# A change to a kernel

A Trainium2 kernel in raw Bass. Each change is traced through the code before it is run; then its result is given, and at the end why.

## The inputs

From the reference program:

~~~python
D_MODEL = 1024
BATCH = 1
SEQ = 512
DEPTH = 1
D_MIX = 2 * D_MODEL
D_POOL = D_MIX // 2
D_MLSTM = D_MIX - D_POOL
POOL_WINDOWS = (2, 4, 8, 16)
N_POOL_GROUPS = len(POOL_WINDOWS)
POOL_GROUP_DIM = D_POOL // N_POOL_GROUPS
N_HEADS = 4
HEAD_DIM = D_MLSTM // N_HEADS
QKV_BLOCK = 4
N_QKV_BLOCKS = D_MLSTM // QKV_BLOCK
CONV_WIDTH = 5
CHUNK = 128
N_DIRS = 2
EPS = 1e-6
NEG_INF = -1e30
DEPTH_2 = 2
N_MIXERS = 2
HEAD_DIM_2 = 64
ROPE_THETA = 10000.0
NORM_EPS = 1e-6
NSA_HEADS = 16
NSA_KV_HEADS = 4
CMP_LEN = 32
CMP_STRIDE = 16
CMP_HIDDEN = 256
SLC_LEN = 64
SLC_TOPK = 16
WIN_LEN = 512
FORCE_BONUS = 1e4
SLC_Q_CHUNK = 16
NSA_IN_DIM = NSA_HEADS * HEAD_DIM_2 + 6 * NSA_KV_HEADS * HEAD_DIM_2 + 3 * NSA_HEADS
SWA_HEADS = 16
SWA_KV_HEADS = 2
SWA_WINDOW = 128
SWA_IN_DIM = SWA_HEADS * HEAD_DIM_2 + 2 * SWA_KV_HEADS * HEAD_DIM_2
Q_BLOCK = 128
D_FF = 2816
CONV_WIDTH_2 = 3
N_A = (DEPTH_2 + 1) // 2
N_B = DEPTH_2 // 2
_drawn_inputs = setup_inputs
def setup_inputs(seed=0):
    out = dict(first_inputs(seed))
    for name, value in second_inputs(seed + 1).items():
        if name != "x":
            out[name + "_2"] = value
    return out
def setup_inputs(seed=0):
    import zlib
    import numpy as np
    out = dict(_drawn_inputs(seed))
    spreads = {}
    factors = {'conv_b': 3.187,
     'nsa_cmp_pe_2': 6.799,
     'nsa_gate_b_2': 3.787,
     'swa_b_qkv_2': 2.982,
     'swa_sinks_2': 59.28,
     'swa_b_o_2': 23.921,
     'ffn_conv_b_2': 3.977,
     'norm_mix_2': 6.056,
     'norm_ffn_2': 2.712,
     'norm_final_2': 7.768}
    for name, (base, spread) in spreads.items():
        noise = np.random.default_rng([zlib.crc32(name.encode()), seed]).standard_normal(out[name].shape)
        drawn = base * np.exp(spread * noise) if base else spread * noise
        out[name] = __import__('jax').numpy.asarray(drawn.astype(out[name].dtype))
    for name, factor in factors.items():
        out[name] = (out[name] * factor).astype(out[name].dtype)
    return out
~~~

## The kernel

This version passes the check below. Parts that the changes do not touch are left out, as marked.

~~~python
from contextlib import ExitStack
import numpy as np
import concourse.bass as bass
from concourse import mybir
F32 = mybir.dt.float32
F32R = mybir.dt.float32r
BF16 = mybir.dt.bfloat16
ALU = mybir.AluOpType
ACT = mybir.ActivationFunctionType
AX = mybir.AxisListType
P = 128
S = 512
NT = S // P
D = 1024
KT = D // P
EPS = 1e-6
HEADS = 4
HD = 256
WINDOWS = (2, 4, 8, 16)
TAPS = 5
UPAD = 2
US = S + 2 * UPAD
HQ = 16
DH = 64
NG = 4
CMP = 31
CP = 32
CLEN = 32
FF = 2816
FT = FF // P
FTAPS = 3
RAW = 4
SPL = 2
STAGES = [("in", 32), ("wo_pool", 8), ("wo_m", 8), ("nsa", 21), ("nsa_o", 8), ("gu0", 2 * FT),
# ... lines 35 to 40 left out
NW = _w
RING = {"in": [0, 1, 2, 3, 4, 5, 6], "gu0": [0, 1, 2, 3, 4, 5], "gu1": [0, 1, 2, 3, 4, 5], "swa": [0, 1, 2, 3, 4, 5]}
BANK, HELD, _last = [], [], {}
for _name, _n in STAGES:
    for _j in range(0 if _name.startswith("down") else _n):
# ... lines 46 to 48 left out
        _last[BANK[-1]] = len(BANK) - 1
def last_in_bank(bank, stage, n):
    return max((T0[stage] + j for j in range(n) if BANK[T0[stage] + j] == bank), default=-1)
XST = [("in", 8), ("wo_pool", 8), ("wo_m", 8), ("nsa", 8), ("nsa_o", 8), ("gu0", 8), ("down0", FT),
# ... lines 53 to 64 left out
NCOL = _c
NROW = 64
POOL_TILES = [(2,), (3,), (4, 5), (6, 7)]
NSA_UNITS = [(c, 1 if i >= 2 else 2, m, i) for i in range(NT) for c in range(0, 8, 1 if i >= 2 else 2) for m in range(2)]
SWA_UNITS = [(c, 2, 0, i) for i in range(NT) for c in range(0, 8, 2)]
def key_tiles(i, swa):
    return range(max(i - 1, 0), i + 1) if swa else range(i + 1)
OUT_DVE = 5
OUT_ORDER = [(0, "dve"), (5, "pool"), (1, "dve"), (2, "dve"), (6, "pool"), (3, "dve"), (4, "dve"), (7, "pool")]
class Steps:
    def __init__(self, eng, sem):
        self.eng, self.sem, self.n, self.off = eng, sem, 0, 0
    def mark(self, ins):
        ins.then_inc(self.sem, 1)
        self.n += 1
        return self.n
    def wait(self, n=None):
        self.eng.wait_ge(self.sem, self.off + (self.n if n is None else n))
def build(nc, a):
    with ExitStack() as ctx:
        def sb(name, shape, dt=F32):
            return ctx.enter_context(nc.sbuf_tensor("sb_" + name, shape, dt))
        def sem(name):
            return ctx.enter_context(nc.semaphore(name))
        R = sb("resid", [P, KT, S])
        XH = sb("x_hi", [P, KT, S], F32R)
        XL = sb("x_lo", [P, KT, S], F32R)
        raw = sb("raw", [P, RAW, KT, P])
        WH = sb("w_hi", [P, SPL, KT, P], F32R)
        WL = sb("w_lo", [P, SPL, KT, P], F32R)
        cols = sb("cols", [P, NCOL])
        rows = sb("rows", [P, NROW])
        ident = sb("ident", [P, P])
        ones = sb("ones", [P, P])
        identb = sb("identb", [P, P], BF16)
        masks = sb("masks", [P, 3, P], BF16)
        cmask = sb("cmask", [P, NT, P], BF16)
        rstd = sb("rstd", [P, S])
        small = sb("small", [P, 160])
        PS = ctx.enter_context(nc.psum_tensor("ps", [P, 8, S], F32))
        NA = 30712
        arena = sb("arena", [P, NA])
        def col(name, k=0):
            return cols[:, COLS[name] + k:COLS[name] + k + 1]
        def carve(at, *shape):
            n = int(np.prod(shape))
            v = arena[:, at:at + n]
            if len(shape) == 2:
                v = v.rearrange("p (a b) -> p a b", b=shape[1])
            if len(shape) == 3:
                v = v.rearrange("p (a b c) -> p a b c", b=shape[1], c=shape[2])
            if len(shape) == 4:
                v = v.rearrange("p (a b c d) -> p a b c d", b=shape[1], c=shape[2], d=shape[3])
            return v
# ... lines 119 to 121 left out
        U = carve(o_u, KT, US)
        H = carve(o_u, NT, 1024)
        MZ = carve(o_mz, KT, S)
        px = [carve(o_mz + 544 * i, 544) for i in range(3)]
        C = carve(o_c, KT, S)
# ... lines 127 to 129 left out
        poolw = carve(o_v, 16, P)
        invc = carve(o_v + 2048, 4, S)
        BD = [carve(o_b + 1024 * i, KT, 32, 4) for i in range(3)]
        wgm = carve(o_b + 3072, 24, 16)
        PW = [carve(o_b, 1280), carve(o_b + 1280, 1280)]
        WD = carve(o_b + 2560, 2, NT, P)
        WE = carve(o_b + 3584, 2, S)
        NM = carve(o_nm, S)
        ACOL = carve(o_nm + S, 8, DH)
        wqkv = carve(o_b + 4480 - 32, 3, KT, 4)
        bdm = carve(o_b + 4544, 32)
        place_w = carve(o_nm, P)
        wg = carve(o_mz + 2048, 96, 16)
        masks32, cmask32 = carve(o_q, 3, P), carve(o_q + 384, NT, P)
# ... lines 144 to 146 left out
        SQ, RMS = carve(0, 2, S), carve(1024, S)
# ... lines 148 to 150 left out
        QN = carve(o + 2048, KT, S)
        KC, VC = carve(o + 6144, 2, S), carve(o + 7168, 2, S)
        KS, KW = carve(o + 8192, 2, S), carve(o + 9216, 2, S)
        VS, VW = carve(o + 10240, NT, NG, 65), carve(o + 11280, NT, NG, 65)
        VN = 96
# ... lines 156 to 159 left out
        OA = carve(o1, NT, 8, 2, DH)
        XB = [carve(o1 + 8192 + 2048 * i, 16, NG, CP) for i in range(2)]
        PE_ = carve(o1 + 8192, 2, 2, S)
        PT_ = carve(o1 + 10240, 2, 2, S)
        o2 = o1 + 12288
        CW2 = carve(o2, 2, 2, P)
        HID = [carve(o2 + 512 + 256 * i, 2, NG, CP) for i in range(2)]
        HIDR = carve(o2 + 1024, NG, 2, 2 * CP)
        BDK = carve(o2 + 1536, 2, P)
        BDV = carve(o2 + 1792, 2, 4, DH)
        RS1 = carve(o2 + 2304, S)
        TS, TM = carve(o2 + 3200, S), carve(o2 + 3712, S)
        GT = carve(o2 + 4224, NT, 48)
        SX = [carve(o1 + 8192 + 512 * i, HQ, CP) for i in range(2)]
        PTC = [carve(o1 + 10240 + 512 * i, 4, P) for i in range(2)]
        assert o2 + 4416 <= NA
        MID = carve(o, FT, S)
        AP_ = carve(o + 11264, 2, S + 2)
        CV = carve(o + 12292, 2, S)
        SA = carve(o + 13316, 2, S)
        TU = carve(o + 14340, 2, S)
        SQ6 = [CV[:, 0], CV[:, 1], SA[:, 0], SA[:, 1]]
        TB = KW
# ... lines 183 to 188 left out
        eps, warm = small[:, 120:121], small[:, 121:122]
        mv = sb("mv", [P, 16, 2])
        rv = sb("rv", [P, 16])
        mb = small[:, 92:108]
        dn = sb("dn", [P, 4])
        consts_in = sem("consts_in")
        x_in = [sem(f"x_in{k}") for k in range(KT)]
        cols_in = sem("cols_in")
        raw_in = [sem(f"raw_in{i}") for i in range(RAW)]
        zero_set = sem("zero_set")
        hi_made = sem("hi_made")
        tile_split = sem("tile_split")
        tile_used = sem("tile_used")
        freed = sem("freed")
        xh_ready, xl_ready = sem("xh_ready"), sem("xl_ready")
        sq_ready, sq_acc, sq_sum, std_ready = sem("sq_ready"), sem("sq_acc"), sem("sq_sum"), sem("std_ready")
        gains_ready, ms_ready = sem("gains_ready"), sem("ms_ready")
        rstd_ready = sem("rstd_ready")
        dve_step = sem("dve_step")
        act_step = sem("act_step")
        normed = sem("normed")
# ... lines 210 to 237 left out
        ff_conv, ff_silu, mid_ready, down_mm = sem("ff_conv"), sem("ff_silu"), sem("mid_ready"), sem("down_mm")
        out_ready, out_done = sem("out_ready"), sem("out_done")
        block = ctx.enter_context(nc.Block())
        def psum(bank, n=S):
            return PS[:, bank, 0:n]
        def xst(name):
            return X0[name]
        @block.sync
        def _(sp):
            for w in range(NW):
                if w >= RAW:
                    sp.wait_ge(tile_split, w - RAW + 1)
                sp.dma_start(raw[:, w % RAW], a["w"][w]).then_inc(raw_in[w % RAW], 16)
                if w == 0:
                    for k in range(KT):
                        sp.dma_start(R[:, k, :], a["x"][:, k, :]).then_inc(x_in[k], 16)
            for k, ready in OUT_ORDER:
                sp.wait_ge(*((out_d, k + 1) if ready == "dve" else (out_p, k - OUT_DVE + 1)))
                sp.dma_start(a["out"][:, k, :], R[:, k, :]).then_inc(out_done, 16)
            sp.wait_ge(out_done, 16 * KT)
        @block.gpsimd
        def _(pool):
            nc.gpsimd.memset(ones[:], 1.0).then_inc(zero_set, 1)
            nc.gpsimd.memset(eps, EPS).then_inc(zero_set, 1)
            for w in range(NW):
                pool.wait_ge(hi_made, w + 1)
                nc.gpsimd.tensor_tensor(WL[:, w % SPL], raw[:, w % RAW], WH[:, w % SPL].bitcast(F32), ALU.subtract
                                        ).then_inc(tile_split, 1)
                if w == W0["wo_m"] + 1:
                    for j in range(KT):
                        pool.wait_ge(yc_ready, j + 1)
                        pool.wait_ge(mz_ready, j + 1)
                        nc.gpsimd.tensor_tensor(MZ[:, j], C[:, j], MZ[:, j], ALU.mult).then_inc(ym_ready, 1)
            pool.wait_ge(rstd_ready, 7)
            for k in range(OUT_DVE, KT):
                pool.wait_ge(gained, k + 1)
                nc.gpsimd.tensor_tensor(R[:, k], R[:, k], rstd[:], ALU.mult).then_inc(out_p, 1)
        @block.scalar
        def _(act):
            step = Steps(act, act_step)
            act.dma_start(cols[:], a["cols"]).then_inc(cols_in, 16)
            def constants():
                for dst, name in ((wqkv, "wqkv"), (bdm, "bdm"), (poolw, "pool_w"),
                                  (invc, "invc"), (wg, "wg"), (ident[:], "ident"), (rows[:], "rows"),
                                  (masks32, "masks"), (cmask32, "cmask"),
                                  (place_w[0:16], "place")):
                    act.dma_start(dst, a[name]).then_inc(consts_in, 16)
            def high(w):
                if w >= NW:
                    return
                act.wait_ge(raw_in[w % RAW], 16 * (w // RAW + 1))
                if w >= SPL:
                    act.wait_ge(tile_used, w - SPL + 1)
                nc.scalar.copy(WH[:, w % SPL], raw[:, w % RAW]).then_inc(hi_made, 1)
            def square(q, k, ready=None):
                if ready:
                    act.wait_ge(*ready(k))
                if k == 0 and q:
                    act.wait_ge(rstd_ready, q)
                if k >= 3:
                    act.wait_ge(sq_acc, 7 * q + k - 2)
                nc.scalar.activation(SQ[:, k % 2] if k else RMS, R[:, k], ACT.Square).then_inc(sq_ready, 1)
            def times_gain(ready, gain, used=0):
                if used:
                    act.wait_ge(tile_used, used)
                for k in range(KT):
                    act.wait_ge(*ready(k))
                    nc.scalar.mul(XH[:, k], R[:, k], col(gain, k)).then_inc(xh_ready, 1)
            def root(q, bank=7):
                nc.scalar.activation(warm, eps, ACT.Sqrt)
                act.wait_ge(sq_sum, q + 1)
                nc.scalar.activation(RMS, psum(bank), ACT.Sqrt, scale=1.0 / D, bias=eps).then_inc(std_ready, 1)
            act.wait_ge(cols_in, 16)
            high(0)
            times_gain(lambda k: (x_in[k], 16), "g_in")
            high(1)
            for k in range(KT):
                square(0, k)
            act.wait_ge(zero_set, 2)
            constants()
            high(2)
            root(0)
            for j in range(1, 32):
                high(j + 2)
                if 8 <= j < 8 + KT:
                    act.wait_ge(conv_ready, j - 7)
                    nc.scalar.activation(C[:, j - 8], C[:, j - 8], ACT.Silu).then_inc(c_ready, 1)
                if 21 <= j < 21 + KT:
                    act.wait_ge(freed, j - 4)
                    nc.scalar.activation(SZ[:, j - 21], SZ[:, j - 21], ACT.Silu).then_inc(sz_ready, 1)
            for j in range(KT):
                act.wait_ge(freed, 25 + j)
                nc.scalar.activation(MZ[:, j], MZ[:, j], ACT.Silu).then_inc(mz_ready, 1)
            act.wait_ge(tile_used, W0["wo_pool"])
            for k in range(KT):
                act.wait_ge(yp_ready, k + 1)
                nc.scalar.copy(XH[:, k], SZ[:, k]).then_inc(xh_ready, 1)
            act.wait_ge(xl_ready, X0["wo_pool"] + KT)
            for j in range(KT):
                act.wait_ge(q_mm, 2 * j + 1)
                nc.scalar.copy(Q1[:, j], psum(2)).then_inc(q_out, 1)
                act.wait_ge(q_mm, 2 * j + 2)
                nc.scalar.copy(K1[:, j], psum(3)).then_inc(q_out, 1)
            act.wait_ge(gate_mm, 1)
            nc.scalar.activation(G16[0:16], PS[0:16, 7, :], ACT.Identity, bias=cols[0:16, COLS["b_gates"]:COLS["b_gates"] + 1]
# ... lines 343 to 355 left out
            def forward_out(h, i):
                n = NT * h + i
                act.wait_ge(den_ready, n + 1)
                nc.scalar.activation(H[:, i, HD * h:HD * (h + 1)], PS[:, 0, 0:HD], ACT.Copy, scale=dn[:, 2:3]
                                     ).then_inc(fwd_out, 1)
# ... lines 361 to 391 left out
            nc.scalar.activation(rv[:, 12:16], rv[:, 12:16], ACT.Sqrt).then_inc(hstd, 1)
            act.wait_ge(tile_used, W0["wo_m"])
            for k in range(KT):
                act.wait_ge(ym_ready, k + 1)
                nc.scalar.copy(XH[:, k], MZ[:, k]).then_inc(xh_ready, 1)
            act.wait_ge(xl_ready, X0["wo_m"] + KT)
            for dst, name in ((cs, "cos"), (sn, "sin"), (CW1[0], "cmp_w1k"), (CW1[1], "cmp_w1v"), (CW2, "cmp_w2")):
                act.dma_start(dst, a[name]).then_inc(consts_in, 16)
            act.wait_ge(rstd_ready, 1)
            act.wait_ge(gains_ready, 1)
            def two_squares(k):
                act.wait_ge(freed, T0["wo_m"] + k + 1)
                if k >= 2:
                    act.wait_ge(sq_acc, 7 + 2 * (k - 1))
                nc.scalar.activation(SQ[:, 0] if k else RMS, R[:, k], ACT.Square).then_inc(sq_ready, 1)
                nc.scalar.activation(SQ[:, 1] if k else rstd[:], R[:, k], ACT.Square, scale=col("g_out", k)
                                     ).then_inc(sq_ready, 1)
# ... lines 409 to 420 left out
            act.wait_ge(rstd_ready, 2)
            nc.scalar.activation(RMS, psum(7), ACT.Sqrt, scale=1.0 / D, bias=eps).then_inc(std_ready, 1)
            for j in range(4, 16):
                high(W0["nsa"] + j + 2)
# ... lines 425 to 432 left out
            def c_exp(i):
                act.wait_ge(cs_arg, i + 1)
                nc.scalar.activation(SX[i % 2], SX[i % 2], ACT.Exp).then_inc(cs_exp, 1)
            def c_tout(i):
                act.wait_ge(cs_t, i + 1)
                if i >= 2:
                    act.wait_ge(cs_o, 2 * (i - 1))
                nc.scalar.copy(PTC[i % 2], psum(6).rearrange("p (g t) -> p g t", g=NG)).then_inc(cs_tout, 1)
            def c_out(i):
                for gp in range(2):
                    act.wait_ge(cs_o, 2 * i + gp + 1)
                    nc.scalar.copy(OA[:, i, 4 * gp:4 * gp + 4].rearrange("p c a d -> p (c a d)"), psum(4 + gp)
                                   ).then_inc(cs_out, 1)
            def values_out(n):
                act.wait_ge(tok_t, n + 2)
                g = 2 * (n % 2)
                nc.scalar.copy((VS, VW)[n // 2][:, :, g:g + 2, 0:DH], psum(7).rearrange("p (t g d) -> p t g d", t=NT, d=DH)
                               ).then_inc(tok_out, 1)
# ... lines 451 to 469 left out
            def attention(units, v0, swa):
# ... lines 471 to 485 left out
                def evac(v):
                    c, pairs, m, i = units[v - v0]
                    n = P * pairs * len(key_tiles(i, swa))
                    act.wait_ge(pt_mm, v + 1)
                    if v >= 2:
                        act.wait_ge(o_mm, v - 1)
                    nc.scalar.copy(PT_[:, v % 2, 1, 0:n], psum(7, n)).then_inc(pt_a, 1)
                last = v0 + len(units)
                exps(v0)
                for v in range(v0, last):
                    if v + 1 < last:
                        exps(v + 1)
                    evac(v)
            def attention_out(stage, n0):
                act.wait_ge(tile_used, W0[stage])
                for c in range(KT):
                    act.wait_ge(oa_mm, n0 + c + 1)
                    nc.scalar.copy(XH[:, c], psum(2 + c % 6)).then_inc(xh_ready, 1)
            def residual_squares(stage, q):
                done = lambda k: (freed, T0[stage] + k + 1)
                for k in range(KT - 1):
                    high(W0[stage] + k + 2)
                    square(q, k, done)
            def ffn(layer, q):
# ... lines 510 to 514 left out
                def silu(f):
                    act.wait_ge(ff_conv, layer * FT + f + 1)
                    nc.scalar.activation(SA[:, f % 2], CV[:, f % 2], ACT.Silu).then_inc(ff_silu, 1)
# ... lines 518 to 524 left out
                def hidden_high(f):
                    act.wait_ge(mid_ready, layer * FT + f + 1)
                    nc.scalar.copy(XH[:, f % 4], MID[:, f]).then_inc(xh_ready, 1)
                act.wait_ge(tile_used, wd)
                for f in range(4):
                    hidden_high(f)
                for f in range(FT):
                    high(wd + f + 2)
                    if f + 4 < FT:
                        act.wait_ge(tile_used, wd + f + 1)
                        hidden_high(f + 4)
            attention(NSA_UNITS, 0, False)
# ... lines 537 to 539 left out
            ffn(0, 3)
            act.wait_ge(tile_used, W0["down0"] + FT - 1)
            for dst, name in ((cs, "cos"), (sn, "sin")):
                act.dma_start(dst, a[name]).then_inc(consts_in, 16)
            times_gain(lambda k: (down_added, k + 1), "g_mix1", W0["swa"])
            for k in range(KT):
# ... lines 546 to 548 left out
            def add_bias(j):
                act.wait_ge(freed, T0["swa"] + j + 1)
                b = TB[:, j % 2]
                bias = col("b_k") if j == 0 else col("b_q", j - 1) if j < 9 else col("b_v")
                nc.scalar.activation(b, b, ACT.Identity, bias=bias).then_inc(qb_ready, 1)
# ... lines 554 to 563 left out
            act.wait_ge(tok_t, 6)
            nc.scalar.copy(VS[:, :, 0:2, 0:DH], psum(7).rearrange("p (t g d) -> p t g d", t=NT, d=DH)).then_inc(tok_out, 1)
            attention(SWA_UNITS, len(NSA_UNITS), True)
            attention_out("swa_o", KT)
# ... lines 568 to 583 left out
        def _(dve):
            step = Steps(dve, dve_step)
            def split_rest(x, gain):
                for k in range(KT):
                    dve.wait_ge(xh_ready, X0[x] + k + 1)
                    nc.vector.scalar_tensor_tensor(XL[:, k], R[:, k], col(gain, k), XH[:, k].bitcast(F32),
                                                   ALU.mult, ALU.subtract).then_inc(xl_ready, 1)
            def add_square(q, k):
                dve.wait_ge(sq_ready, 8 * q + k + 1)
                if 7 * q + k > 1:
                    dve.wait_ge(sq_acc, 7 * q + k - 1)
                nc.vector.tensor_tensor(RMS, RMS, SQ[:, k % 2], ALU.add).then_inc(sq_acc, 1)
            def add_two_squares(k):
                for n, total in enumerate((RMS, rstd[:])):
                    dve.wait_ge(sq_ready, 8 + 2 * k + n + 1)
                    dve.wait_ge(sq_acc, 7 + max(2 * (k - 2) + n + 1, 0))
                    nc.vector.tensor_tensor(total, total, SQ[:, n], ALU.add).then_inc(sq_acc, 1)
            def inverse(q, out):
                dve.wait_ge(std_ready, q + 1)
                nc.vector.reciprocal(out, RMS).then_inc(rstd_ready, 1)
                dve.wait_ge(rstd_ready, q + 1)
            def product(stage, j):
                dve.wait_ge(tile_used, W0[stage] + j + 1)
                return BANK[T0[stage] + j]
            def lo(stage, k, src):
                dve.wait_ge(xh_ready, X0[stage] + k + 1)
                nc.vector.tensor_tensor(XL[:, k], src, XH[:, k].bitcast(F32), ALU.subtract).then_inc(xl_ready, 1)
            def add_residual(stage, bias=None, tiles=range(KT), behind=None):
                for k in tiles:
                    b = product(stage, k)
                    if bias:
                        ins = nc.vector.scalar_tensor_tensor(R[:, k], psum(b), col(bias, k), R[:, k], ALU.add, ALU.add)
                    else:
                        ins = nc.vector.tensor_tensor(R[:, k], psum(b), R[:, k], ALU.add)
                    ins.then_inc(freed, 1)
                    if behind and k >= 1:
                        behind(k - 1)
            def norm_tile(k, gain, by):
                nc.vector.scalar_tensor_tensor(R[:, k], R[:, k], col(gain, k), by, ALU.mult, ALU.mult).then_inc(normed, 1)
            dve.wait_ge(cols_in, 16)
            split_rest("in", "g_in")
            for k in range(1, KT):
                add_square(0, k)
            g2 = cols[:, COLS["g_mix0"]:COLS["g_mix0"] + KT]
            nc.vector.tensor_tensor(g2, g2, cols[:, COLS["g_out"]:COLS["g_out"] + KT], ALU.mult).then_inc(gains_ready, 1)
            inverse(0, rstd[:])
            step.mark(nc.vector.memset(U[:, :, 0:UPAD], 0.0))
            step.mark(nc.vector.memset(U[:, :, US - UPAD:US], 0.0))
            step.wait()
            def set_up(j):
                if j == 1:
                    dve.wait_ge(consts_in, 16 * 10)
                if 1 <= j <= 3:
                    nc.vector.tensor_tensor(
                        BD[j - 1], wqkv[:, j - 1].unsqueeze(2).broadcast_to([P, KT, 32, 4]),
                        bdm.unsqueeze(1).unsqueeze(3).broadcast_to([P, KT, 32, 4]), ALU.mult).then_inc(bd_ready, 1)
                if j == 4:
                    for dst, src in ((identb[:], ident[:]), (masks[:], masks32), (cmask[:], cmask32)):
# ... lines 642 to 659 left out
            for j in range(KT):
# ... lines 661 to 675 left out
                step.wait()
                nc.vector.tensor_tensor(pooled[:, j], dst[:, 0:S], x[:, 8:8 + S], ALU.subtract).then_inc(pooled_ready, 1)
            for j in range(KT):
                b = product("in", 16 + j)
# ... lines 680 to 712 left out
            step.wait()
            nc.vector.tensor_tensor(A[0:64], PS[0:64, 6, :], F[0:64], ALU.subtract).then_inc(a_ready, 1)
            dve.wait_ge(a_ready, 1)
            M = t
            step.mark(nc.vector.tensor_tensor_scan(M[0:32], one5[0:32], A[0:32], 0.0, ALU.mult, ALU.max))
            step.mark(nc.vector.tensor_tensor_scan(M[32:64, ::-1], one5[32:64, ::-1], A[32:64, ::-1], 0.0, ALU.mult, ALU.max))
            step.wait()
            nc.vector.tensor_scalar(NM[0:64], M[0:64], -1.0, None, ALU.mult).then_inc(nm_ready, 1)
            nc.vector.tensor_tensor(FM[0:64], F[0:64], M[0:64], ALU.add).then_inc(fm_ready, 1)
            add_residual("wo_pool", tiles=range(2))
# ... lines 723 to 726 left out
            def weights(h):
                for d in range(2):
                    dve.wait_ge(m_bc, 2 * h + d + 1)
                    nc.vector.tensor_tensor(WD[:, d], psum(6 + d).rearrange("p (j t) -> p j t", j=NT),
                                            masks[:, d].unsqueeze(1).broadcast_to([P, NT, P]), ALU.add).then_inc(wd_ready, 1)
                if h >= 1:
                    dve.wait_ge(num_mm, 8 * h)
# ... lines 734 to 770 left out
            def variance(h0, h1):
                nc.vector.tensor_scalar(rv[:, NT * h0:NT * h1], mv[:, NT * h0:NT * h1, 1], EPS, None, ALU.add
                                        ).then_inc(var_ready, 1)
# ... lines 774 to 788 left out
            def add_skip(j):
                dve.wait_ge(yt_mm, j + 1)
                dve.wait_ge(skip_ready, j + 1)
                nc.vector.scalar_tensor_tensor(C[:, j], psum(2 + j % 6), col("mh", j), C[:, j], ALU.mult, ALU.add
                                               ).then_inc(yc_ready, 1)
# ... lines 794 to 797 left out
            for n in range(12, 16):
                hh = H[:, n % NT, HD * (n // NT):HD * (n // NT + 1)]
                nc.vector.tensor_scalar(hh, hh, mv[:, n, 0:1], rv[:, n:n + 1], ALU.subtract, ALU.mult).then_inc(xhat_last, 1)
            add_skip(1)
            for j in range(2, KT):
# ... lines 803 to 806 left out
            def behind_wo_m(k):
                if k >= 1:
                    add_two_squares(k)
                if k == 1:
                    for kv in range(2):
                        step.mark(nc.vector.memset(XB[kv], 0.0))
                if k == 2:
                    step.mark(nc.vector.memset(BDV, 0.0))
                    step.mark(nc.vector.memset(VS[:, :, :, DH:DH + 1], 1.0))
                    step.mark(nc.vector.memset(VW[:, :, :, DH:DH + 1], 1.0))
                    step.mark(nc.vector.memset(v_pad, 0.0))
                    step.mark(nc.vector.memset(BDK, 0.0))
# ... lines 819 to 882 left out
            def tokens(j):
                b = product("nsa", 16 + j)
                if j >= 2:
                    dve.wait_ge(tok_t, j - 1)
                nc.vector.tensor_tensor((TS, TM)[j % 2], psum(b), rstd[:], ALU.mult).then_inc(freed, 1)
# ... lines 888 to 955 left out
            def attention(units, v0, swa):
                def maxima(v):
# ... lines 958 to 970 left out
                    dve.wait_ge(nmax, v + 1)
                    nc.vector.tensor_tensor(ske[:, v % 4, :, 0:pairs], low, sink, ALU.subtract).then_inc(qb_raw, 1)
                def evac(v):
                    c, pairs, m, i = units[v - v0]
                    n = P * pairs * len(key_tiles(i, swa))
                    dve.wait_ge(pt_mm, v + 1)
                    if v >= 2:
                        dve.wait_ge(o_mm, v - 1)
                    nc.vector.tensor_copy(PT_[:, v % 2, 0, 0:n], psum(6, n)).then_inc(pt_d, 1)
# ... lines 980 to 1012 left out
                for v in range(v0, last):
# ... lines 1014 to 1017 left out
                    output(v)
            def attention_out(stage, n0):
                for c in range(KT):
                    dve.wait_ge(oa_mm, n0 + c + 1)
                    lo(stage, c, psum(2 + c % 6))
            def ffn(layer):
# ... lines 1024 to 1028 left out
                def rest(f):
                    dve.wait_ge(xh_ready, X0[f"down{layer}"] + f + 1)
                    nc.vector.tensor_tensor(XL[:, f % 4], MID[:, f], XH[:, f % 4].bitcast(F32), ALU.subtract).then_inc(xl_ready, 1)
                def hidden(f):
                    b = f % 2
# ... lines 1034 to 1056 left out
                for k in range(KT):
                    if k < KT - 1:
                        dve.wait_ge(down_mm, (KT - 1) * layer + k + 1)
                    else:
                        dve.wait_ge(tile_used, W0[f"down{layer}"] + FT)
                    nc.vector.tensor_tensor(R[:, k], psum(k), R[:, k], ALU.add).then_inc(down_added, 1)
            attention(NSA_UNITS, 0, False)
# ... lines 1064 to 1075 left out
            step.mark(nc.vector.memset(VS[:, :, :, DH:DH + 1], 1.0))
            dve.wait_ge(consts_in, 16 * 17)
            t0 = T0["swa"]
            for j in range(10):
# ... lines 1080 to 1103 left out
        def _(pe):
            mm = nc.tensor.matmul
            def norm(q):
                pe.wait_ge(sq_acc, 7 * (q + 1))
                if q == 0:
                    pe.wait_ge(zero_set, 2)
                mm(psum(7), ones[:], RMS, start=True, stop=True).then_inc(sq_sum, 1)
            def two_norms():
                pe.wait_ge(sq_acc, 7 * 3)
                mm(psum(7), ones[:], RMS, start=True, stop=True).then_inc(sq_sum, 1)
                mm(psum(6), ones[:], rstd[:], start=True, stop=True).then_inc(sq_sum, 1)
            def wait_bank(t):
                if HELD[t] >= 0:
                    pe.wait_ge(freed, HELD[t] + 1)
            def channel_major(stage, j, n, xname=None):
                w, t = W0[stage] + j, T0[stage] + j
                x = X0[xname or stage]
                wait_bank(t)
                pe.wait_ge(tile_split, w + 1)
                s = w % SPL
                for k in range(KT):
                    if j == 0:
                        pe.wait_ge(xh_ready, x + k + 1)
                        pe.wait_ge(xl_ready, x + k + 1)
                    out = psum(BANK[t])
                    mm(out, WH[:, s, k], XH[:, k], start=(k == 0), stop=False)
                    mm(out, WH[:, s, k], XL[:, k], start=False, stop=False)
                    ins = mm(out, WL[:, s, k], XH[:, k], start=False, stop=(k == KT - 1))
                ins.then_inc(tile_used, 1)
            def linear(stage, n=KT, q=None):
                for j in range(n):
                    channel_major(stage, j, n)
                    if j == 1 and q is not None:
                        two_norms() if q == 2 else norm(q)
            def turn_values(n, src, ready, value, bank_free):
                pe.wait_ge(ready, value)
                if bank_free:
                    pe.wait_ge(tok_out, bank_free - 1)
                for i in range(NT):
                    ins = nc.tensor.transpose(PS[:, 7, P * i:P * (i + 1)], src[:, P * i:P * (i + 1)], ident[:])
                ins.then_inc(tok_t, 1)
            def head_scores(h):
                for j in range(NT):
                    if h >= 1:
                        pe.wait_ge(p_ready, 8 * (h - 1) + 2 * j + 2)
                    for e in range(2):
                        ins = mm(psum(2 + j), K1[:, 2 * h + e, P * j:P * (j + 1)], Q1[:, 2 * h + e], start=(e == 0), stop=(e == 1))
                    ins.then_inc(s_mm1, 1)
# ... lines 1152 to 1180 left out
            pe.wait_ge(g16, 1)
            mm(psum(6), place_w[0:16], G16[0:16], start=True, stop=True).then_inc(g_placed, 1)
            pe.wait_ge(q_out, 2 * KT)
            pe.wait_ge(vt_out, KT)
# ... lines 1185 to 1196 left out
            def maxima_rows(h):
                if h == 0:
                    pe.wait_ge(nm_ready, 1)
                    pe.wait_ge(acol_ready, 1)
                else:
                    pe.wait_ge(w_exp, 8 * h)
                    pe.wait_ge(wd_ready, 2 * h)
                for d in range(2):
                    q = slice(32 * d, 32 * d + 32)
                    mm(psum(6 + d), ident[q, 32 * d + h:32 * d + h + 1].broadcast_to([32, P]), NM[q], start=True, stop=True
                       ).then_inc(m_bc, 1)
            def numerators(h):
                pe.wait_ge(p_ready, 8 * (h + 1))
                for i in range(NT):
                    for d in range(2):
                        n = 8 * h + 2 * i + d
                        if n >= 2:
                            pe.wait_ge((fwd_out, bwd_out)[d], NT * h + i)
                        js = range(i + 1) if d == 0 else range(i, NT)
                        for j in js:
                            at = offs[d][j] + (P * (i - j) if d == 0 else P * i)
                            ins = mm(PS[:, n % 2, 0:257], PW[d][:, at:at + P], V1[:, j, h], start=(j == js[0]), stop=(j == js[-1]))
                        ins.then_inc(num_mm, 1)
# ... lines 1220 to 1241 left out
            pe.wait_ge(xb_ready, 32)
            pe.wait_ge(consts_in, 16 * 15)
            for kv in range(2):
                for ht in range(2):
# ... lines 1246 to 1274 left out
            def c_turn(i):
                pe.wait_ge(cs_norm, i + 1)
                if i >= 1:
                    pe.wait_ge(cs_tout, i)
                for n in range(4):
                    ins = nc.tensor.transpose(PS[:, 6, P * n:P * (n + 1)],
                                              SX[i % 2][:, 4 * n:4 * n + 4].rearrange("p r c -> p (r c)"), ident[:])
                ins.then_inc(cs_t, 1)
            def c_out(i):
                pe.wait_ge(cs_tout, i + 1)
                for n in range(4):
                    if i >= 1 and n % 2 == 0:
                        pe.wait_ge(cs_out, 2 * (i - 1) + n // 2 + 1)
                    ins = mm(PS[:, 4 + n // 2, 256 * (n % 2):256 * (n % 2) + 256], PTC[i % 2][:, n],
                             BDV[:, n // 2].rearrange("p r d -> p (r d)"), start=True, stop=True)
                    if n % 2 == 1:
                        ins.then_inc(cs_o, 1)
# ... lines 1292 to 1317 left out
            def attention(units, v0, swa):
                def score(v):
# ... lines 1320 to 1322 left out
                    K = KS[:, 0] if swa else (KS, KW)[m][:, c // 4]
# ... lines 1324 to 1335 left out
                def turn(v):
                    c, pairs, m, i = units[v - v0]
                    pe.wait_ge(p_exp, v + 1)
                    if v >= 1:
                        pe.wait_ge(pt_d, v)
                        pe.wait_ge(pt_a, v)
                    for hh in range(2):
                        for n in range(pairs * len(key_tiles(i, swa))):
                            ins = nc.tensor.transpose(PS[:, 6 + hh, P * n:P * (n + 1)], PE_[:, v % 2, hh, P * n:P * (n + 1)],
                                                      ident[:])
                    ins.then_inc(pt_mm, 1)
# ... lines 1347 to 1366 left out
                for v in range(v0, last):
# ... lines 1368 to 1371 left out
                    output(v)
            def attention_out(stage, n0, units):
                pe.wait_ge(o_done, units)
                for c in range(KT):
                    if c >= 6:
                        pe.wait_ge(xl_ready, X0[stage] + c - 5)
                    for i in range(NT):
                        ins = nc.tensor.transpose(PS[:, 2 + c % 6, P * i:P * (i + 1)], OA[:, i, c].rearrange("p a d -> p (a d)"),
                                                  ident[:])
                    ins.then_inc(oa_mm, 1)
            def ffn(layer, q):
                st, sd = f"gu{layer}", f"down{layer}"
                w0, t0, x0 = W0[st], T0[st], X0[st]
                wd, xd = W0[sd], X0[sd]
                linear(st, 2 * FT, q)
                order = sorted(range(KT), key=lambda k: last_in_bank(k, st, 2 * FT))
                for f in range(FT):
                    s, x = (wd + f) % SPL, f % 4
                    pe.wait_ge(tile_split, wd + f + 1)
                    pe.wait_ge(xh_ready, xd + f + 1)
                    pe.wait_ge(xl_ready, xd + f + 1)
                    for k in (order if f == 0 else range(KT)):
                        if f == 0 and last_in_bank(k, st, 2 * FT) >= 0:
                            pe.wait_ge(freed, last_in_bank(k, st, 2 * FT) + 1)
                        mm(psum(k), WH[:, s, k], XH[:, x], start=(f == 0), stop=False)
                        mm(psum(k), WH[:, s, k], XL[:, x], start=False, stop=False)
                        ins = mm(psum(k), WL[:, s, k], XH[:, x], start=False, stop=(f == FT - 1))
                        if f == FT - 1 and k < KT - 1:
                            ins.then_inc(down_mm, 1)
                    ins.then_inc(tile_used, 1)
            attention(NSA_UNITS, 0, False)
            attention_out("nsa_o", 0, len(NSA_UNITS))
# ... lines 1404 to 1418 left out
            pe.wait_ge(sq_acc, 7 * 6 + 3)
            mm(psum(0), ones[:], RMS, start=False, stop=True).then_inc(sq_sum, 1)
def _tiles(w):
    k, m = w.shape
    return np.ascontiguousarray(w.reshape(KT, P, m // P, P).transpose(2, 1, 0, 3))
def _vec(v):
    return v.reshape(-1, P).T
_QUADS = [np.arange(16 * q, 16 * q + 16) for q in range(2)]
PERM = np.concatenate([np.concatenate([x, x + 32]) for x in _QUADS])
def _constants():
    r, c = np.arange(P)[:, None], np.arange(P)[None, :]
    low = np.float32(-1e30)
    masks = np.stack([np.where(m, np.float32(0), low) for m in (c >= r, c <= r, c > r)], 1)
# ... lines 1432 to 1435 left out
    cmask = np.ascontiguousarray(cm.reshape(NT, P, P).transpose(1, 0, 2))
# ... lines 1437 to 1440 left out
    invc = (1.0 / np.stack(counts)).astype(np.float32)
# ... lines 1442 to 1444 left out
    freq = np.tile(PERM % 32, 2)
    sign = np.tile(np.where(PERM < 32, -1.0, 1.0), 2).astype(np.float32)[:, None]
    place = np.zeros((16, P), np.float32)
# ... lines 1448 to 1457 left out
def _layout(i):
# ... lines 1459 to 1485 left out
    def put(name, v):
        c[:, COLS[name]:COLS[name] + v.shape[1]] = v
# ... lines 1488 to 1498 left out
    put("pe_k", np.tile(pe[0].T[PERM], (2, 1)))
    put("pe_v", np.tile(pe[1].T, (2, 1)))
# ... lines 1501 to 1514 left out
def kernel(**inputs):
    import concourse.bacc as bacc
    from concourse.bass_utils import run_bass_kernel_spmd
    nc = bacc.Bacc("TRN2", target_bir_lowering=False, num_devices=1)
    arrays = {**_constants(), **_layout(inputs)}
    arrays = {f"in_{n}": np.ascontiguousarray(v) for n, v in arrays.items()}
    aps = {n[3:]: nc.dram_tensor(n, v.shape, mybir.dt.from_np(v.dtype), kind="ExternalInput").ap() for n, v in arrays.items()}
    aps["out"] = nc.dram_tensor("out", (P, KT, S), F32, kind="ExternalOutput").ap()
    build(nc, aps)
    r = run_bass_kernel_spmd(nc, [arrays], core_ids=[0])
    got = r.results[0]["out"]
    return np.ascontiguousarray(got.transpose(2, 1, 0).reshape(1, S, D))
~~~

## The check

Each version is built for the chip and then run in the instruction-level simulator with its race detector on. The run must end, and the outputs must be finite and agree with the reference within bounds. A version can fail by a data race, a semaphore race, a deadlock, NaN or inf, wrong values, a read of memory that it has not written, or a refusal by the build. The simulator fills memory that was never written with NaN and refuses most reads of bytes that still belong to an earlier tile.

## Change 1, to the kernel above

~~~diff
--- before.py
+++ after.py
@@ -197,6 +197,7 @@
         raw_in = [sem(f"raw_in{i}") for i in range(RAW)]
         zero_set = sem("zero_set")
         hi_made = sem("hi_made")
+        w0_hi, w0_lo = sem("w0_hi"), sem("w0_lo")
         tile_split = sem("tile_split")
         tile_used = sem("tile_used")
         freed = sem("freed")
@@ -244,13 +245,24 @@
             return X0[name]
         @block.sync
         def _(sp):
-            for w in range(NW):
-                if w >= RAW:
-                    sp.wait_ge(tile_split, w - RAW + 1)
+            def constants():
+                for dst, name in ((wqkv, "wqkv"), (bdm, "bdm"), (poolw, "pool_w"),
+                                  (invc, "invc"), (wg, "wg"), (ident[:], "ident"), (rows[:], "rows"),
+                                  (masks32, "masks"), (cmask32, "cmask"),
+                                  (place_w[0:16], "place")):
+                    sp.dma_start(dst, a[name]).then_inc(consts_in, 16)
+            for k in range(KT):
+                sp.dma_start(R[:, k, :], a["x"][:, k, :]).then_inc(x_in[k], 16)
+            for w in range(1, RAW):
+                sp.dma_start(raw[:, w], a["w"][w]).then_inc(raw_in[w], 16)
+            sp.wait_ge(zero_set, 2)
+            constants()
+            for w in range(RAW, NW):
+                if w == RAW:
+                    sp.wait_ge(w0_lo, 1)
+                else:
+                    sp.wait_ge(tile_split, w - RAW)
                 sp.dma_start(raw[:, w % RAW], a["w"][w]).then_inc(raw_in[w % RAW], 16)
-                if w == 0:
-                    for k in range(KT):
-                        sp.dma_start(R[:, k, :], a["x"][:, k, :]).then_inc(x_in[k], 16)
             for k, ready in OUT_ORDER:
                 sp.wait_ge(*((out_d, k + 1) if ready == "dve" else (out_p, k - OUT_DVE + 1)))
                 sp.dma_start(a["out"][:, k, :], R[:, k, :]).then_inc(out_done, 16)
@@ -259,8 +271,10 @@
         def _(pool):
             nc.gpsimd.memset(ones[:], 1.0).then_inc(zero_set, 1)
             nc.gpsimd.memset(eps, EPS).then_inc(zero_set, 1)
-            for w in range(NW):
-                pool.wait_ge(hi_made, w + 1)
+            for w in range(1, NW):
+                if w == 1:
+                    pool.wait_ge(xl_ready, KT)
+                pool.wait_ge(hi_made, w)
                 nc.gpsimd.tensor_tensor(WL[:, w % SPL], raw[:, w % RAW], WH[:, w % SPL].bitcast(F32), ALU.subtract
                                         ).then_inc(tile_split, 1)
                 if w == W0["wo_m"] + 1:
@@ -275,13 +289,11 @@
         @block.scalar
         def _(act):
             step = Steps(act, act_step)
-            act.dma_start(cols[:], a["cols"]).then_inc(cols_in, 16)
-            def constants():
-                for dst, name in ((wqkv, "wqkv"), (bdm, "bdm"), (poolw, "pool_w"),
-                                  (invc, "invc"), (wg, "wg"), (ident[:], "ident"), (rows[:], "rows"),
-                                  (masks32, "masks"), (cmask32, "cmask"),
-                                  (place_w[0:16], "place")):
-                    act.dma_start(dst, a[name]).then_inc(consts_in, 16)
+            act.dma_start(cols[:, 0:KT], a["cols"][:, 0:KT]).then_inc(cols_in, 16)
+            act.dma_start(raw[:, 0], a["w"][0]).then_inc(raw_in[0], 16)
+            act.dma_start(cols[:, KT:], a["cols"][:, KT:]).then_inc(cols_in, 16)
+            act.wait_ge(zero_set, 2)
+            nc.scalar.copy(warm, eps)
             def high(w):
                 if w >= NW:
                     return
@@ -308,13 +320,12 @@
                 act.wait_ge(sq_sum, q + 1)
                 nc.scalar.activation(RMS, psum(bank), ACT.Sqrt, scale=1.0 / D, bias=eps).then_inc(std_ready, 1)
             act.wait_ge(cols_in, 16)
-            high(0)
             times_gain(lambda k: (x_in[k], 16), "g_in")
+            square(0, 0)
+            square(0, 1)
             high(1)
-            for k in range(KT):
+            for k in range(2, KT):
                 square(0, k)
-            act.wait_ge(zero_set, 2)
-            constants()
             high(2)
             root(0)
             for j in range(1, 32):
@@ -620,8 +631,13 @@
                         behind(k - 1)
             def norm_tile(k, gain, by):
                 nc.vector.scalar_tensor_tensor(R[:, k], R[:, k], col(gain, k), by, ALU.mult, ALU.mult).then_inc(normed, 1)
+            dve.wait_ge(raw_in[0], 16)
+            nc.vector.tensor_copy(WH[:, 0], raw[:, 0]).then_inc(w0_hi, 1)
+            dve.wait_ge(w0_hi, 1)
+            nc.vector.tensor_tensor(WL[:, 0], raw[:, 0], WH[:, 0].bitcast(F32), ALU.subtract).then_inc(w0_lo, 1)
             dve.wait_ge(cols_in, 16)
             split_rest("in", "g_in")
+            dve.wait_ge(cols_in, 32)
             for k in range(1, KT):
                 add_square(0, k)
             g2 = cols[:, COLS["g_mix0"]:COLS["g_mix0"] + KT]
@@ -1119,7 +1135,7 @@
                 w, t = W0[stage] + j, T0[stage] + j
                 x = X0[xname or stage]
                 wait_bank(t)
-                pe.wait_ge(tile_split, w + 1)
+                pe.wait_ge(tile_split, w)
                 s = w % SPL
                 for k in range(KT):
                     if j == 0:
@@ -1130,10 +1146,35 @@
                     mm(out, WH[:, s, k], XL[:, k], start=False, stop=False)
                     ins = mm(out, WL[:, s, k], XH[:, k], start=False, stop=(k == KT - 1))
                 ins.then_inc(tile_used, 1)
+            def first_tile():
+                pe.wait_ge(w0_hi, 1)
+                for k in range(KT):
+                    pe.wait_ge(xh_ready, k + 1)
+                    mm(psum(BANK[0]), WH[:, 0, k], XH[:, k], start=(k == 0), stop=False)
+                pe.wait_ge(w0_lo, 1)
+                for k in range(KT):
+                    mm(psum(BANK[0]), WL[:, 0, k], XH[:, k], start=False, stop=False)
+                for k in range(KT):
+                    pe.wait_ge(xl_ready, k + 1)
+                    ins = mm(psum(BANK[0]), WH[:, 0, k], XL[:, k], start=False, stop=(k == KT - 1))
+                ins.then_inc(tile_used, 1)
+            def second_tile():
+                pe.wait_ge(hi_made, 1)
+                for k in range(KT):
+                    mm(psum(BANK[1]), WH[:, 1, k], XH[:, k], start=(k == 0), stop=False)
+                for k in range(KT):
+                    mm(psum(BANK[1]), WH[:, 1, k], XL[:, k], start=False, stop=False)
+                pe.wait_ge(tile_split, 1)
+                for k in range(KT):
+                    ins = mm(psum(BANK[1]), WL[:, 1, k], XH[:, k], start=False, stop=(k == KT - 1))
+                ins.then_inc(tile_used, 1)
             def linear(stage, n=KT, q=None):
                 for j in range(n):
-                    channel_major(stage, j, n)
-                    if j == 1 and q is not None:
+                    if stage == "in" and j < 2:
+                        second_tile() if j else first_tile()
+                    else:
+                        channel_major(stage, j, n)
+                    if j == (3 if stage == "in" else 1) and q is not None:
                         two_norms() if q == 2 else norm(q)
             def turn_values(n, src, ready, value, bank_free):
                 pe.wait_ge(ready, value)
@@ -1387,7 +1428,7 @@
                 order = sorted(range(KT), key=lambda k: last_in_bank(k, st, 2 * FT))
                 for f in range(FT):
                     s, x = (wd + f) % SPL, f % 4
-                    pe.wait_ge(tile_split, wd + f + 1)
+                    pe.wait_ge(tile_split, wd + f)
                     pe.wait_ge(xh_ready, xd + f + 1)
                     pe.wait_ge(xl_ready, xd + f + 1)
                     for k in (order if f == 0 else range(KT)):
~~~

### Trace

1. Hunks in order.
- New semaphores `w0_hi`, `w0_lo`.
- Sync queue: `x` loads go first, then raw slots 1 to 3, then `constants()` behind `zero_set` 2, then w from 4 up; w=4 waits `w0_lo`, later w wait `tile_split` w-4.
- GpSimd: loop starts at w=1, with `xl_ready` 8 once and `hi_made` w.
- ScalarE head: `cols` load in two parts, both on `cols_in`; raw slot 0 load; early `copy(warm, eps)`.
- ScalarE body: `high(0)` goes; `square(0, 0)` and `square(0, 1)` precede `high(1)`; the constants leave.
- VectorE: splits weight 0 into `WH[:, 0]`, `WL[:, 0]`; later waits `cols_in` 32.
- TensorE: `tile_split` threshold w instead of w+1, in `channel_major` and in `ffn`; `first_tile`, `second_tile`; the norm of "in" moves from j==1 to j==3.

2. Is the renumbering consistent? `high(1)` gives `hi_made` 1, `high(2)` gives 2, so `high(w)` gives w. GpSimd at w=1 waits 1 and gives `tile_split` 1; at w=2 waits 2. `channel_major` at j=2 waits `tile_split` 2, which is weight 2. In `ffn`, weight wd+f waits wd+f. The last weight NW-1 gives count NW-1. The printed thresholds agree.

3. Are raw slots reused too early? w=4 goes to slot 0 after `w0_lo` 1, whose VectorE subtract reads `raw[:, 0]` last; the preceding copy finished by `dve.wait_ge(w0_hi, 1)`. w=5 waits `tile_split` 1, the split of weight 1, and that split follows `high(1)`'s read through `hi_made`. w=7 waits 3. `high(4)` waits `raw_in[0]` 32: the first 16 is the ScalarE load, and the second load is issued only after `w0_lo`, hence after the first landed. These close.

4. Who writes `WH[:, 0]` and `WL[:, 0]` before use? VectorE copies fp32 to F32R in SBUF and subtracts into `WL`, both legal operands. `first_tile` waits `w0_hi` before `WH` and `w0_lo` before `WL`. `high(2)` overwrites slot 0 only after `tile_used` 1, after the last matmul of `first_tile`; GpSimd's w=2 write follows `hi_made` 2. The DVE read of `WH[:, 0]` precedes `w0_lo`, which TensorE had seen. Closed.

5. Accumulation groups: `first_tile` opens with start at k=0 into `BANK[0]`, and only the last `XL` product has stop. `second_tile` uses `BANK[1]`. It has no `xh_ready` or `xl_ready` wait, but `first_tile` on the same engine waited both up to 8. `RING["in"]` holds banks 0 to 6, so bank 7 for the norm is apart. The dropped `wait_bank` for tiles 0 and 1 loses nothing: the ring has not turned yet.

6. Constants on the sync queue: one `consts_in` total of 160 still arrives, and VectorE waits 16 * 10. `zero_set` 2 comes from GpSimd memsets that wait for nothing. Offsets in lines 119 to 121 are left out, so overlap with `SQ` and `RMS` is not decided by the printed offsets alone.

7. `nc.scalar.copy(warm, eps)` follows `zero_set` 2, so eps is written. `square(0, 0)` reads `R[:, 0]` after `times_gain` waited `x_in[0]`. `square(0, 1)` writes `SQ[:, 1]` with no earlier reader. Squares 3 to 7 wait `sq_acc` from VectorE, which comes after `split_rest`, needing only `xh_ready`; no ring there.

8. Can `cols_in` 16 be met by the wrong load? Both parts are issued before any `cols_in` wait, and both add 16 to it. ScalarE and VectorE then wait only for 16. The Trainium skill's DMA page says the 16 counts independent engine completions, and that two DMAs in flight on one semaphore can fill a threshold before the first has landed. So 16 may be a mix of both parts while some of `cols[:, 0:KT]` is unwritten. This is a real hazard, schedule dependent. Whether `g_in` is in the first KT columns is set in lines 53 to 64, left out.

9. Does moving the norm keep ScalarE and TensorE free of a cycle? ScalarE order is `high(1)`, squares 2 to 7, `high(2)`, `root(0)`, then `for j in range(1, 32): high(j + 2)`, whose first trip is `high(3)`. `root(0)` holds the queue at `act.wait_ge(sq_sum, q + 1)`, that is `sq_sum` 1, so `high(3)` cannot begin before it.

10. Who gives `sq_sum` 1? `norm(0)`, whose `mm(psum(7), ones[:], RMS, ...)` increments it. In `linear` it now follows `if j == (3 if stage == "in" else 1)`, after `channel_major("in", 3)`. The call for "in" lies in the omitted lines 1152 to 1180; the special case for "in" inside `linear` shows that it goes through this function with a q for its norm.

11. Run the trips. Tile 0: `w0_hi`, `xh_ready`, `w0_lo`, `xl_ready` all arrive; `tile_used` 1. Tile 1: `hi_made` 1 and `tile_split` 1 arrive; `tile_used` 2. Tile 2 waits `tile_split` 2: `high(2)` runs after `tile_used` 1, `hi_made` reaches 2, GpSimd splits weight 2, and tile 2 completes with `tile_used` 3. Tile 3 waits `tile_split` 3: GpSimd at w=3 waits `hi_made` 3, which only `high(3)` gives. That call sits behind `root(0)`, which waits for `sq_sum` 1, which sits behind tile 3 on TensorE.

12. Could anything else lift a count? The VectorE copy of weight 0 increments `w0_hi`, not `hi_made`, and its subtract increments `w0_lo`, not `tile_split`. The only printed `sq_sum` increments come from `norm`, `two_norms` and the tail of TensorE, all behind tile 3. VectorE meanwhile stops in `inverse(0, rstd[:])` on `std_ready` 1, which `root(0)` gives. In the old order the norm followed tile 1, which needed only `high(0)` and `high(1)`, both ahead of `root(0)`. The cycle therefore comes with this change and holds on every schedule.

13. Weighing: the shared `cols_in` threshold is a possible semaphore race and is met earlier in time, if the detector treats loads of one queue as unordered. The ring ScalarE `root(0)` to TensorE tile 3 to GpSimd weight 3 to ScalarE `high(3)` is certain once the omitted call passes q=0. It ranks first. The forecast is a stop with all engines waiting, with the `cols_in` race as the alternative report.

Verdict before the run: it deadlocks (chance of passing: 4 in 100).

### Result

The version failed with a semaphore race.

~~~text
SemaphoreRace: Activation (I-1033) waits for semaphore $109 cols_in >= 16, which can be met by Activation (I-1027) (incremented it to 16) and also by Activation (I-1029) (incremented it to 32): on hardware the wait may pass after either.
~~~

## Trying a fix

Step 8 found it: I-1027 and I-1029 are the two `cols` loads, both on `cols_in`, and ScalarE's I-1033 waits for 16. The rest needs its own semaphore. Steps 10 to 11 show a likely deadlock behind it; issuing `high(3)` before `root(0)` breaks that.

~~~diff
--- before.py
+++ after.py
@@ -195,4 +195,5 @@
         x_in = [sem(f"x_in{k}") for k in range(KT)]
         cols_in = sem("cols_in")
+        cols_rest = sem("cols_rest")
         raw_in = [sem(f"raw_in{i}") for i in range(RAW)]
         zero_set = sem("zero_set")
@@ -292,5 +293,5 @@
             act.dma_start(cols[:, 0:KT], a["cols"][:, 0:KT]).then_inc(cols_in, 16)
             act.dma_start(raw[:, 0], a["w"][0]).then_inc(raw_in[0], 16)
-            act.dma_start(cols[:, KT:], a["cols"][:, KT:]).then_inc(cols_in, 16)
+            act.dma_start(cols[:, KT:], a["cols"][:, KT:]).then_inc(cols_rest, 16)
             act.wait_ge(zero_set, 2)
             nc.scalar.copy(warm, eps)
@@ -328,7 +329,9 @@
                 square(0, k)
             high(2)
+            high(3)
             root(0)
             for j in range(1, 32):
-                high(j + 2)
+                if j > 1:
+                    high(j + 2)
                 if 8 <= j < 8 + KT:
                     act.wait_ge(conv_ready, j - 7)
@@ -638,5 +641,5 @@
             dve.wait_ge(cols_in, 16)
             split_rest("in", "g_in")
-            dve.wait_ge(cols_in, 32)
+            dve.wait_ge(cols_rest, 16)
             for k in range(1, KT):
                 add_square(0, k)
~~~

Each `cols` semaphore now has one load, so 16 names one event. `high(3)` needs `raw_in[3]` 16 and `tile_used` 2, neither behind `root(0)`; tile 3 and the norm can then follow, and weight 3 is still split once. One semaphore is added. The remaining risk is in left-out lines: `g_in` must likely lie in the first KT columns, and no hidden wait may use the old weight count. Chance of passing: 83 in 100.

The patched version passed the check.

The check passed, so the race is gone: each `cols` part has its own semaphore, which cures it. No run reached the deadlock or tested the `high(3)` hunk alone, and that half rests on a left-out call, as the try's "likely" says. The pass supports the guess about `g_in`. The change keeps its split load and later norm. The patched version was not run on a chip.

## Why change 1 failed

With two DMAs on one semaphore, an increment that a wait did not count is safe only when it is ordered after the wait or after the increments counted. The second load's increment is ordered after neither. The message reports that ambiguity, and the Trainium skill's DMA page says why one queue does not remove it: completion is not FIFO per issuing engine.

The original kernel was protected by having a single `cols` load as the only increment of `cols_in`.

A run on a chip could go wrong too (not run): the wait may pass on mixed completions while some of the gain columns are stale. The page reports stale reads of this kind for one trn2 test program.

The trace in hindsight. Step 8 reached the cause, but step 13 misranked it. It made the race depend on whether "the detector treats loads of one queue as unordered". The DMA page already says that completion is not FIFO per issuing engine. The two increments with no wait between them are printed, so the ambiguity exists on every schedule; only stale data depends on timing. Step 13 even noted that the wait comes "earlier in time". It precedes `root(0)` in ScalarE's order, so it should have ranked first.

Step 8's "VectorE then wait only for 16" omits VectorE's later wait for `cols_in` 32.

The ring of steps 9 to 12 was not shown by the failing run, which stopped earlier. The code supports it, given the omitted call with q=0. The patched version lacks it: `high(3)` now precedes `root(0)`, and the loop's first trip skips it.

To carry over. When two DMAs increment one semaphore, as after a load is split in two, a wait for the first 16 is ambiguous even on one queue, unless the second increment is ordered after that wait or after the first load's completion. Rank such a wait by its place in program order against any later deadlock.
